# A change to a kernel

A Trainium2 kernel in raw Bass. Each change is traced through the code before it is run; then its result is given, and at the end why.

## The inputs

From the reference program:

~~~python
D_MODEL = 1024
BATCH = 1
SEQ = 256
DEPTH = 4
DEC_BATCH = 8
DEC_SEQ = 1
PAST_LEN = 2048
PAGE_SIZE = 128
N_MIXERS = 3
D_FF = 4 * D_MODEL
RMS_EPS = 1e-6
NEG_BIG = -1e30
GDN_HEADS = 8
GDN_DK = D_MODEL // GDN_HEADS
GDN_DV = D_MODEL // GDN_HEADS
GDN_KEY = GDN_HEADS * GDN_DK
GDN_VAL = GDN_HEADS * GDN_DV
GDN_CONV_CH = 2 * GDN_KEY + GDN_VAL
GDN_IN = GDN_CONV_CH + GDN_VAL + 2 * GDN_HEADS
CONV_W = 4
GDN_CHUNK = 64
ML_HEADS = 4
ML_DV = D_MODEL // ML_HEADS
ML_DK = ML_DV // 2
ML_IN = ML_HEADS * (2 * ML_DK + ML_DV) + D_MODEL + 2 * ML_HEADS
ML_CHUNK = 64
GATE_CAP = 15.0
RW_HEAD = 64
RW_HEADS = D_MODEL // RW_HEAD
RW_DECAY_LORA = 64
RW_A_LORA = 64
RW_GATE_LORA = 160
RW_GN_EPS = 64e-5
N_GDN_LAYERS = (DEPTH + 2) // 3
N_MLSTM_LAYERS = (DEPTH + 1) // 3
N_RWKV_LAYERS = DEPTH // 3
kernel_name = "hybrid_gdn_mlstm_rwkv7_decode_step"
~~~

The reference program's inputs, by name, type and shape:

~~~text
x_prompt: float32 [1, 256, 1024]
x_sample: float32 [8, 1, 1024]
state_gdn_conv: float32 [2, 8, 3, 3072]
state_gdn_S: float32 [2, 8, 8, 128, 128]
state_mlstm_C: float32 [1, 8, 4, 128, 256]
state_mlstm_n: float32 [1, 8, 4, 128]
state_mlstm_m: float32 [1, 8, 4]
state_rwkv_shift: float32 [1, 8, 1024]
state_rwkv_S: float32 [1, 8, 16, 64, 64]
norm_mix: float32 [4, 1024]
norm_ffn: float32 [4, 1024]
norm_final: float32 [1024]
gdn_w_in: float32 [2, 1024, 4112]
gdn_conv_w: float32 [2, 3072, 4]
gdn_a_log: float32 [2, 8]
gdn_dt_bias: float32 [2, 8]
gdn_norm_w: float32 [2, 128]
gdn_w_out: float32 [2, 1024, 1024]
ml_w_in: float32 [1, 1024, 3080]
ml_b_if: float32 [1, 8]
ml_norm_w: float32 [1, 1024]
ml_w_out: float32 [1, 1024, 1024]
rw_mu: float32 [1, 6, 1024]
rw_w_rkv: float32 [1, 3, 1024, 1024]
rw_w_o: float32 [1, 1024, 1024]
rw_w0: float32 [1, 1024]
rw_w1: float32 [1, 1024, 64]
rw_w2: float32 [1, 64, 1024]
rw_a0: float32 [1, 1024]
rw_a1: float32 [1, 1024, 64]
rw_a2: float32 [1, 64, 1024]
rw_g1: float32 [1, 1024, 160]
rw_g2: float32 [1, 160, 1024]
rw_k_k: float32 [1, 1024]
rw_k_a: float32 [1, 1024]
rw_r_k: float32 [1, 16, 64]
rw_lnx_w: float32 [1, 1024]
rw_lnx_b: float32 [1, 1024]
ffn_w1: float32 [4, 1024, 4096]
ffn_w2: float32 [4, 4096, 1024]
~~~

## The kernel

This version passes the check below. Parts that the changes do not touch are left out, as marked.

~~~python
import concourse.bass as bass
from concourse import mybir
from contextlib import ExitStack
import math
F32 = mybir.dt.float32
F32R = mybir.dt.float32r
ALU = mybir.AluOpType
ACT = mybir.ActivationFunctionType
AX = mybir.AxisListType
P = 128
D = 1024
KT = D // P
SEQ = 256
NS = 8
T = SEQ + NS
C = 128
FF = 4 * D
DEPTH = 4
GH = 8
MH = 4
RH = 16
UNIT = 256
# ... lines 23 to 29 left out
ML_SCALE = P ** -0.5
RMS_EPS = 1e-6
# ... lines 32 to 43 stand in the diff
class Slots:
    def __init__(self, parts):
        self.parts = parts
# ... lines 47 to 50 left out
        self.hi, self.lo = hi, lo
# ... lines 52 to 55 left out
        self.waited, self.given, self.handed = {}, {}, {}
        self.tiles = self.units = self.parts = 0
    def seen(self, sem, n=1):
        self.waited[sem] = self.waited.get(sem, 0) + n
        return self.waited[sem]
    def up(self, sem, n=1):
        self.given[sem] = self.given.get(sem, 0) + n
        return n
    def own(self, sem):
        return self.given.get(sem, 0)
    def expect(self, sem, n=1):
        self.handed[sem] = self.handed.get(sem, 0) + n
        return self.handed[sem]
def flat(ap, n):
    names = "abcd"[:len(ap.shape)]
    v = ap.rearrange(" ".join(names) + " -> (" + " ".join(names) + ")")
    return v.rearrange("(r n) -> r n", n=n)
def hybrid_trunk(nc, a, o):
    ctx = ExitStack()
    with ctx:
# ... lines 76 to 80 left out
        hn = sb("hn", [P, KT, T])
        acts = sb("acts", [P, 8 * KT, T])
        ring = sb("ring", [P, RING, KT, UNIT])
        st = sb("st", [P, 64, P])
# ... lines 85 to 87 left out
        ones = sb("ones", [P, P])
        upper = sb("upper", [P, P])
        negm = sb("negm", [P, P])
        vec1 = sb("vec1", [P, P])
        vec2 = sb("vec2", [P, 58])
# ... lines 93 to 101 left out
        rstd = sb("rstd", [P, 2, T])
# ... lines 103 to 121 left out
        ps = [four_banks[:, 512 * i:512 * (i + 1)] for i in range(4)]
# ... lines 123 to 160 left out
        ms_ev = semaphore("ms_ev")
        on_ev = semaphore("on_ev")
        osq_ok = semaphore("osq_ok")
        rT_ev = semaphore("rT_ev")
# ... lines 165 to 167 left out
        sq_ok = semaphore("sq_ok")
# ... lines 169 to 186 left out
        rstd_ok = semaphore("rstd_ok")
# ... lines 188 to 192 left out
        gdn_ev = semaphore("gdn_ev")
# ... lines 194 to 214 left out
        x_upd = semaphore("x_upd")
# ... lines 216 to 234 left out
        sw_ev = semaphore("sw_ev")
        mx_ev = sw_ev
        vec_ok = semaphore("vec_ok")
# ... lines 238 to 262 left out
        lin_rdy = semaphore("lin_rdy")
        whi_ok = semaphore("whi_ok")
        wlo_ok = semaphore("wlo_ok")
        hnh_ok = semaphore("hnh_ok")
        hnl_ok = semaphore("hnl_ok")
# ... lines 268 to 274 left out
        ms_mm = semaphore("ms_mm")
        on_mm = semaphore("on_mm")
        rT_mm = semaphore("rT_mm")
# ... lines 278 to 300 left out
        rg_mm = semaphore("rg_mm")
        shT_mm = semaphore("shT_mm")
        sw_mm = semaphore("sw_mm")
        vec_T = semaphore("vec_T")
# ... lines 305 to 330 left out
        crow_in = semaphore("crow_in")
# ... lines 332 to 336 left out
        vec_in = semaphore("vec_in")
        wba_in = semaphore("wba_in")
        x_in = semaphore("x_in")
# ... lines 340 to 356 left out
        qs_ok = semaphore("qs_ok")
# ... lines 358 to 363 left out
        taps_ok = semaphore("taps_ok")
# ... lines 365 to 378 left out
        ssq_ok = qs_ok
# ... lines 380 to 386 left out
        ac_step = semaphore("ac_step")
        dv_step = semaphore("dv_step")
        po_step = semaphore("po_step")
        w_in = [semaphore(f"w_in{n}") for n in range(RING)]
        def A(i, n=1):
            return acts[:, 8 * i:8 * (i + n), :]
        QK6, AT6 = (A(5).rearrange("p a b -> p (a b)")[:, D * i:D * (i + 1)].rearrange("p (m c) -> p m c", m=16)
                    for i in range(2))
        QS = A(6).rearrange("p a b -> p (a b)")[:, 0:2 * D].rearrange("p (h t) -> p h t", h=GH)
# ... lines 396 to 407 left out
        def rowbuf(i, nrow, ncol):
            return acts[0:nrow, 8 * i:, :].rearrange("p a b -> p (a b)")[:, 0:ncol]
# ... lines 410 to 443 left out
        early = A(2).rearrange("p a b -> p (a b)")[:, 4 * T:8 * T]
# ... lines 445 to 467 left out
        lo = [rt(T) for _ in range(2)]
# ... lines 469 to 487 left out
        SW_BANK, DOT_BANK, CT_BANKS, MVV_BANK = 4, 5, (6, 6), 7
# ... lines 489 to 495 left out
        def on(name, shape, base, tiles=0):
            return nc.alloc_sbuf_tensor_at(name, shape, F32R, offset=place[base] + 4 * T * tiles)
        w_mlp = on("w_mlp", [P, SPLITS, 2, KT, P], "st")
        w_gdn = on("w_gdn", [P, SPLITS, 2, KT, P], "tri")
        w_mlstm = on("w_mlstm", [P, SPLITS, 2, KT, P], "acts", 4 * KT)
# ... lines 501 to 506 stand in the diff
        krow_r, vrow_r = (nc.alloc_sbuf_tensor_at(n, [P, 2 * P], F32R, offset=place["rows"] + 4 * (T + NS) * i)
                          for i, n in enumerate(("krow_r", "vrow_r")))
        gout_hi = on("gout_hi", [P, KT, T], "acts", 3 * KT)
        w_gout = Slots([nc.alloc_sbuf_tensor_at(f"w_gout{n}", [P, 2, KT, P], F32R, offset=place["acts"] + 8 * D * n) for n in range(3)]
                       + [nc.alloc_sbuf_tensor_at("w_gout3", [P, 2, KT, P], F32R, offset=place["vk"])])
# ... lines 512 to 536 left out
        y_part = rstd[:, 0, 0:8].rearrange("p (t u) -> p t u", t=2)
        ys_part = rstd[0:NS, 0, 8:10]
        y_rs, ys_rs = rstd[:, 0, 10:12], rstd[0:NS, 0, 12:13]
# ... lines 540 to 545 stand in the diff
        def lora_units():
# ... lines 547 to 558 left out
        def split_units(w, n_cols, space, kch=1):
            for n in range(n_cols // UNIT):
                for kc in range(kch):
                    src = w[kc * D:(kc + 1) * D, n * UNIT:(n + 1) * UNIT].rearrange("(k p) n -> p k n", p=P)
# ... lines 563 to 565 left out
        def key_units(w):
            assert len(units) % RING + KT // UT <= RING
            for n in range(KT // UT):
                src = w[:, n * UNIT:(n + 1) * UNIT].rearrange("(k p) n -> p k n", p=P)
# ... lines 570 to 573 left out
        def value_units(w):
            for n in range(KT // UT):
                src = w[:, n * UNIT:(n + 1) * UNIT].rearrange("(k p) n -> p k n", p=P)
# ... lines 577 to 583 left out
        def linear_units(w, n_cols):
            for n in range(n_cols // UNIT):
                src = w[:, n * UNIT:(n + 1) * UNIT].rearrange("(k p) n -> p k n", p=P)
# ... lines 587 to 608 left out
        for n, (copies, _) in enumerate(units):
# ... lines 610 to 628 left out
        def _(sp):
            for t in range(2):
                sp.dma_start(rowbuf(1 + t, P, D), a["x_prompt"][0, t * P:(t + 1) * P, :]).then_inc(x_in, 16)
            sp.dma_start(rowbuf(3, NS, D), a["x_sample"][:, 0, :]).then_inc(x_in, 16)
            def small_vectors():
# ... lines 634 to 640 stand in the diff
                    for q in range(NP):
                        sp.wait_ge(su_ev, 3 + q)
                        sp.dma_start(o["rS_s"][0, :, 2 * q:2 * q + 2].rearrange("s h v k -> (h v) s k"), rS[:, q]).then_inc(
                            ss_out, 16)
                for j, first in enumerate(gdn_out):
                    if n == first + RING:
                        for i in range(GH):
                            h = OUTER[i][0]
                            sp.wait_ge(op_ev, 48 * j + 2 * i + 2)
                            sp.dma_start(o["gdn_S_s"][j, :, h].rearrange("s k v -> k s v"),
                                         st[:].rearrange("p (s h) d -> p h s d", h=GH)[:, h]).then_inc(ss_out, 16)
                if n >= RING:
                    used, value = units[n - RING][1]
                    sp.wait_ge(used, value)
# ... lines 655 to 661 stand in the diff
                sp.wait_ge(yg_ok, 6 + t)
                sp.dma_start(o["y_p"][0, t * P:(t + 1) * P, :], y_row[:, t, :]).then_inc(y_out, 16)
            sp.wait_ge(yg_ok, 9)
            sp.dma_start(o["y_s"][:, 0, :], ys_row).then_inc(y_out, 16)
        @block.tensor
        def _(pe):
            count = Counts()
            last_read = {}
            def mm(out, lhsT, rhs, start=True, stop=True):
                return nc.tensor.matmul(out, lhsT, rhs, start=start, stop=stop)
            def tp(out, in_):
                n = in_.shape[0]
                return nc.tensor.transpose(out, in_, ident[0:n, 0:n])
# ... lines 675 to 678 left out
            def norm(sq, summed=0, b=7, entry=False):
                pe.wait_ge(*last_read[b])
                if summed:
                    pe.wait_ge(ssq_ok, count.seen(ssq_ok))
                    last = mm(ps[b][:, 0:T], ones[:], sq[:, 0, :], True, summed == KT)
                    count.seen(sq_ok, summed)
                for k in range(summed, KT):
                    if entry and k == KT - 1:
                        keep_busy(5, 192)
                    pe.wait_ge(sq_ok, count.seen(sq_ok))
                    last = mm(ps[b][:, 0:T], ones[:], sq[:, k, :], k == 0, k == KT - 1)
                last.then_inc(ms_mm, count.up(ms_mm))
                last_read[b] = ms_ev, count.expect(ms_ev)
                if entry:
                    keep_busy(5, *[256] * 6, 128)
# ... lines 694 to 712 left out
            def abreast(hi, lo, evac, ready, banks):
                base = count.tiles
                pe.wait_ge(wlo_ok, count.parts + UT)
                for t in range(UT):
                    pe.wait_ge(*last_read[(base + t) % banks])
                for k in range(KT):
                    pe.wait_ge(ready, count.seen(ready))
                    for t in range(UT):
                        part = count.parts + t
                        w_hi, w_lo = (parts[part][3][:, part % SPLITS, i] for i in range(2))
                        out = ps[(base + t) % banks][:, 0:T]
                        mm(out, w_hi[:, k, :], hi[:, k, :], k == 0, False)
                        mm(out, w_hi[:, k, :], lo[:, k, :], False, False)
                        last = mm(out, w_lo[:, k, :], hi[:, k, :], False, k == KT - 1)
                        if k == KT - 1:
                            last.then_inc(lin_rdy, count.up(lin_rdy))
                for t in range(UT):
                    done = evac(t)
                    last_read[(base + t) % banks] = done, count.expect(done)
                count.parts += UT
                count.tiles += UT
# ... lines 734 to 740 stand in the diff
                for u in range(1 if paired else 0, n_cols // UNIT):
                    for kc in range(kch):
# ... lines 743 to 774 left out
            def out_tile(n):
                pe.wait_ge(*last_read[(count.tiles + n) % 8])
                pe.wait_ge(wlo_ok, count.parts + n + 1)
                part = count.parts + n
# ... lines 779 to 808 left out
            def invert64(fill, x_, m_, z_, w_):
# ... lines 810 to 813 left out
                for l in range(LEVELS64):
# ... lines 815 to 843 left out
                    for h in range(2):
                        pe.wait_ge(Q_ev, count.seen(Q_ev))
                        pe.wait_ge(P_ev, count.seen(P_ev))
                        banks = (2 * h, 2 * h + 1)
# ... lines 848 to 860 left out
            def gdn(j):
# ... lines 862 to 870 stand in the diff
                    pe.wait_ge(crow_in, count.seen(crow_in, 16))
                    for h in range(2):
                        b = 4 + h
# ... lines 874 to 879 stand in the diff
                    pe.wait_ge(g_ok, count.seen(g_ok))
# ... lines 881 to 886 left out
                def cumulate_decays():
# ... lines 888 to 898 left out
                def sum_squares():
                    pe.wait_ge(l2sq_ok, count.seen(l2sq_ok))
                    b = 6
                    pe.wait_ge(*last_read[b])
                    for h in range(GH):
                        hot = ehot[:, 31 - h:63 - h]
                        mm(ps[b][64:96, 0:T], hot, A(5, 2)[:, GH + h, :], h == 0, h == GH - 1)
                        mm(ps[b][96:128, 0:T], hot, A(5, 2)[:, h, :], h == 0, h == GH - 1)
                    pe.wait_ge(kqs_ok, count.seen(kqs_ok))
                    mm(ps[b][:, T:T + GH * NS], ones[:], qk_s).then_inc(sums_mm, count.up(sums_mm))
                    last_read[b] = smp_ok, count.expect(smp_ok)
# ... lines 910 to 930 left out
                def decay_exponents():
# ... lines 932 to 951 left out
                    gram(1, 6)
# ... lines 953 to 960 stand in the diff
                    pe.wait_ge(st_in, count.seen(st_in, 16))
# ... lines 962 to 1700 left out
            def final_rows(u):
                for n in (2 * u, 2 * u + 1):
                    pe.wait_ge(*last_read[(y_tile + n) % 8])
                    for t in range(2):
                        at = t * 2 * P + n % 2 * P
                        last = tp(y_bank(2 * u)[:, at:at + P], x[:, n, t * P:(t + 1) * P])
                last.then_inc(y_mm, count.up(y_mm))
                if u % 2:
# ... lines 1709 to 1751 stand in the diff
                split_linear(h1_split[:, 0], h1_split[:, 1], D, x_upd, h1_ok, kch=4,
                             hooks={1: lambda: final_rows(0), 2: lambda: final_rows(1)} if i == DEPTH - 1 else {2: shift_states} if i == 1 else ())
# ... lines 1754 to 1756 left out
        def _(ac):
            count = Counts()
            def act(out, in_, f, bias=0.0, scale=1.0):
                return nc.scalar.activation(out, in_, f, bias=bias, scale=scale)
            def exp_ln_table():
                nc.scalar.preload_act_table_set("natural_log_exp_and_others")
            def c(i, n=P):
                return cst[0:n, i:i + 1]
            def rsqrt(out, tmp, in_, eps, scale, evac, done, exp_bias=None, power=-0.5):
                act(tmp, in_, ACT.Ln, bias=eps, scale=scale).then_inc(evac, count.up(evac))
# ... lines 1767 to 1796 stand in the diff
                    if k == KT - 2:
                        for _ in range(LEAD):
                            weight_hi()
                    ac.wait_ge(x_upd, count.seen(x_upd))
                    act(hn_split[:, 0, k, :], x[:, k, :], ACT.Copy, scale=vec1[:, V_MIX + KT + k:V_MIX + KT + k + 1]).then_inc(
# ... lines 1802 to 1814 left out
            def weight_hi():
                n, t, _, space = parts[count.parts]
                ac.wait_ge(w_in[n % RING], 16 * wloads[n])
                if count.parts >= SPLITS:
                    used, value = parts[count.parts - SPLITS][2]
                    ac.wait_ge(used, value)
                act(space[:, count.parts % SPLITS, 0], ring[:, n % RING, :, t * P:(t + 1) * P],
                    ACT.Copy).then_inc(whi_ok, count.up(whi_ok))
                count.parts += 1
            def gate_weights_hi(n):
                ac.wait_ge(wba_in, count.seen(wba_in, 64))
                act(wb_cut(wb_hi[:], n), wb_cut(wb_raw, n), ACT.Copy).then_inc(hnh_ok, count.up(hnh_ok))
            def mixer_hi(hi, weights=()):
                for k in range(KT):
                    ac.wait_ge(hn_ok, count.seen(hn_ok))
                    act(hi[:, k, :], hn[:, k, :], ACT.Copy).then_inc(hnh_ok, count.up(hnh_ok))
                    if k in weights:
                        weight_hi()
# ... lines 1833 to 1880 left out
            def invert64(fill, x_, z_):
# ... lines 1882 to 1889 left out
                for l in range(LEVELS64):
# ... lines 1891 to 1895 left out
                    for h in range(2):
                        if l:
                            new_half(x_ if l < LEVELS64 - 1 else z_, h)
# ... lines 1899 to 1909 stand in the diff
                    ac.wait_ge(gabs_ok, count.seen(gabs_ok))
                    gates = (slice(0, GH), slice(32, 32 + GH))
                    for r in gates:
# ... lines 1913 to 1918 left out
                def silu_tile(n):
# ... lines 1920 to 1922 left out
                    if n < 16:
                        ac.wait_ge(ac_step, count.own(ac_step))
                        act(A(5, 2)[:, n, 0:SEQ].rearrange("p (a b t) -> p a b t", a=2, b=2), to, ACT.Square)
# ... lines 1926 to 1933 stand in the diff
                            ac.wait_ge(ac_step, count.own(ac_step) - 1)
# ... lines 1935 to 1943 stand in the diff
                    if n == 19:
                        ac.wait_ge(sconv_ok, count.seen(sconv_ok))
                        act(acts[:, 0:16, SEQ:T], acts[:, 0:16, SEQ:T], ACT.Silu).then_inc(qks_ok, count.up(qks_ok))
                        ac.wait_ge(qks_ok, count.own(qks_ok))
                        act(A(5, 2)[:, 0:16, SEQ:T], acts[:, 0:16, SEQ:T], ACT.Square).then_inc(l2sq_ok, count.up(l2sq_ok))
# ... lines 1949 to 1962 left out
                    if n in (29, 30):
                        ac.wait_ge(da_ok, count.seen(da_ok, 2))
                        part = AT6 if n == 29 else QK6
# ... lines 1966 to 2047 left out
                weight_hi()
                weight_hi()
# ... lines 2050 to 2055 stand in the diff
                    ac.wait_ge(mbias_ok, count.seen(mbias_ok))
                    ac.wait_ge(mgate_mm, count.seen(mgate_mm))
# ... lines 2058 to 2144 left out
                weight_hi()
# ... lines 2146 to 2151 stand in the diff
                    act(A(dst)[:, n, :], ps[(count.tiles - 1) % 8][:, 0:T], f,
                        bias=0.0 if bias is None else vec2[:, bias + n:bias + n + 1]).then_inc(rk_ev, count.up(rk_ev))
# ... lines 2154 to 2286 left out
                def square(q):
                    ac.wait_ge(cent_mm, count.seen(cent_mm))
                    act(A(7)[:, q, :], ps[4 + q % 2][:, 0:T], ACT.Square).then_inc(gsq_ok, count.up(gsq_ok))
# ... lines 2290 to 2315 left out
                out_projection(2)
# ... lines 2317 to 2331 stand in the diff
                mlp(i)
            count.seen(x_upd, KT)
# ... lines 2334 to 2338 left out
            for t in range(2):
                part = y_row[:, t, 0:6 * P]
# ... lines 2341 to 2344 left out
        def _(dv):
            count = Counts()
            def tt(out, in0, in1, op):
                return nc.vector.tensor_tensor(out, in0, in1, op)
# ... lines 2349 to 2352 left out
            def stt(out, in0, s, op0, in1, op1):
# ... lines 2354 to 2362 stand in the diff
                    if hi is not None and k > 1:
# ... lines 2364 to 2378 stand in the diff
                tt(h1[:, n % 2, :], ps[(count.tiles - 1) % 8][:, 0:T], rstd[:, 1, :], ALU.mult).then_inc(dv_step, count.up(dv_step))
                dv.wait_ge(dv_step, count.own(dv_step))
                tt(x[:, n, :], x[:, n, :], h1[:, n % 2, :], ALU.add).then_inc(x_upd, count.up(x_upd))
# ... lines 2382 to 2392 left out
            def weight_lo():
                n, t, _, space = parts[count.parts]
                count.parts += 1
                dv.wait_ge(whi_ok, count.parts)
                hi, lo = (space[:, (count.parts - 1) % SPLITS, i] for i in range(2))
                tt(lo, ring[:, n % RING, :, t * P:(t + 1) * P], hi, ALU.subtract).then_inc(
                    wlo_ok, count.up(wlo_ok))
            def gate_weights_lo(n):
                dv.wait_ge(hnh_ok, count.seen(hnh_ok))
                tt(wb_cut(wb_lo[:], n), wb_cut(wb_raw, n), wb_cut(wb_hi[:], n), ALU.subtract).then_inc(hnl_ok, count.up(hnl_ok))
            def mixer_lo_tile(hi, k):
                dv.wait_ge(hnh_ok, count.seen(hnh_ok))
                tt(mixer_lo[:, k, :], hn[:, k, :], hi[:, k, :], ALU.subtract).then_inc(hnl_ok, count.up(hnl_ok))
            def split_lo(i, k):
                if k == 6 and i == 1:
                    dv.wait_ge(ml_out, prompt_stores(i))
# ... lines 2409 to 2414 stand in the diff
                    hn_split[:, 0, k, :], ALU.subtract).then_inc(hnl_ok, count.up(hnl_ok))
# ... lines 2416 to 2423 left out
            def mlp(i):
# ... lines 2425 to 2435 left out
                for n in range(FF // P):
                    if i == 0 and n == FF // P - LEAD:
                        gate_weights_lo(MH)
                        for k in range(KT - 2):
# ... lines 2440 to 2445 stand in the diff
                    if n % 8 >= 6:
                        if n == 6:
                            dv.wait_ge(rstd_ok, count.seen(rstd_ok))
                        scaled_residual_tile(2 * (n // 8) + n % 8 - 6)
                        if i == 0 and n >= FF // P - 2:
# ... lines 2451 to 2456 stand in the diff
                    if i == DEPTH - 1 and n in (18, 26):
                        final_gain(n // 8 - 2)
                    if n < FF // P - LEAD:
# ... lines 2460 to 2479 left out
            def invert64(fill, x_, w_):
                for l in range(LEVELS64):
                    for h in range(2):
# ... lines 2483 to 2486 left out
                        else:
                            tt(x_[:, 8 * h:8 * h + 8, :], bc(ids[:], 8, 1), mats8(h), ALU.subtract).then_inc(Q_ev, count.up(Q_ev))
                        if (l, h) in fill:
                            fill[l, h]()
                    for h in range(2):
# ... lines 2492 to 2504 stand in the diff
                    dv.wait_ge(gate_mm, count.seen(gate_mm))
                    ts(rows[ga, 3, 0:T], ps[6][ga, 0:T], gp[:, 1:2], ALU.add)
# ... lines 2507 to 2519 left out
                def sample_conv(a0, a1):
                    copy(swin[:, a0:a1, :, 3], tail[:, 3:, a0:a1].rearrange("p s n -> p n s")).then_inc(dv_step, count.up(dv_step))
                    dv.wait_ge(dv_step, count.own(dv_step))
                    tt(swin[:, a0:a1], swin[:, a0:a1], bc(cw[:, a0:a1], NS, 2), ALU.mult).then_inc(dv_step, count.up(dv_step))
                    dv.wait_ge(dv_step, count.own(dv_step))
                    nc.vector.tensor_reduce(acts[:, a0:a1, SEQ:T], swin[:, a0:a1], AX.X, ALU.add).then_inc(
                        sconv_ok, count.up(sconv_ok))
# ... lines 2527 to 2533 stand in the diff
                        last = stt(y, src[:, 0:SEQ - lag], cw[:, n, tap:tap + 1], ALU.mult, y, ALU.add)
                        if tap < 2:
                            last.then_inc(dv_step, count.up(dv_step))
                            dv.wait_ge(dv_step, count.own(dv_step))
# ... lines 2538 to 2552 stand in the diff
                        tt(glm[0:2 * GH, :].rearrange("p (c h) -> p c h", c=4), bc(RG[0:2 * GH, HD - 1:SEQ:HD], GH, 2),
# ... lines 2554 to 2556 left out
                    if n == 21:
# ... lines 2558 to 2564 stand in the diff
                    dv.wait_ge(spread_mm, count.seen(spread_mm))
                    tt(part[:, 8 * half:8 * half + 8, :], mats8(b), negC[:, 8 * half:8 * half + 8, :], ALU.add).then_inc(
# ... lines 2567 to 2702 left out
                def raw_tile(n):
                    dv.wait_ge(lin_rdy, count.tiles + n + 1)
                    tt(acts[:, n, :], ps[n % 4][:, 0:T], rstd[:, 1, :], ALU.mult).then_inc(mx_ev, count.up(mx_ev))
# ... lines 2706 to 2917 left out
            def rwkv(j):
# ... lines 2919 to 3143 left out
                        output_lo(3)
                for k in range(4, KT):
# ... lines 3146 to 3175 stand in the diff
            dv.wait_ge(y_mm, count.seen(y_mm))
            dv.wait_ge(osqr_ok, count.seen(osqr_ok))
            nc.vector.tensor_reduce(y_rs, y_part, AX.X, ALU.add).then_inc(yg_ok, 1)
            dv.wait_ge(rstd_ok, count.seen(rstd_ok))
# ... lines 3180 to 3190 left out
        def _(po):
            count = Counts()
            gp_ = nc.gpsimd
            def load(dst, src, done):
                po.dma_start(dst, src).then_inc(done, count.up(done, 16))
# ... lines 3196 to 3313 left out
            def sum_squares(sq, n):
                po.wait_ge(sq_ok, count.seen(sq_ok))
                for k in range(1, n):
                    po.wait_ge(sq_ok, count.seen(sq_ok))
                    if k > 1:
                        po.wait_ge(po_step, count.own(po_step))
                    last = gp_.tensor_tensor(sq[:, 0, :], sq[:, 0, :], sq[:, k, :], ALU.add)
                    if k < n - 1:
                        last.then_inc(po_step, count.up(po_step))
                last.then_inc(ssq_ok, count.up(ssq_ok))
                count.seen(sq_ok, KT - n)
            def load_gdn(i):
# ... lines 3326 to 3328 left out
                for q in range(2):
                    for n in range(2):
                        load(wb_at[:, n, q], a["gdn_w_in"][j][4 * P * n:4 * P * (n + 1), 4 * D + GH * (1 - q):4 * D + GH * (2 - q)].rearrange(
                            "(k p) n -> p k n", p=P), wba_in)
                load(gp[:, 0:1], a["gdn_a_log"][j].rearrange("(h a) -> h a", a=1), gp_in)
                load(gp[:, 1:2], a["gdn_dt_bias"][j].rearrange("(h a) -> h a", a=1), gp_in)
                load(cw[:], a["gdn_conv_w"][j].rearrange("(n p) t -> p n t", p=P), cw_in)
                if i:
# ... lines 3337 to 3343 stand in the diff
                po.wait_ge(mrow_ok, count.seen(mrow_ok))
                load(o["m_p"][0, 0].rearrange("(h a) -> h a", a=1), rows[0:MH, 2, 0:1], ml_out)
                for s in range(NS):
                    load(o["m_s"][0, s].rearrange("(h a) -> h a", a=1), rows[0:MH, 2, SEQ + s:SEQ + s + 1], ml_out)
# ... lines 3348 to 3371 left out
            def rwkv(j):
# ... lines 3373 to 3377 left out
                for n in range(4):
                    part = rST[:, 2 * n:2 * n + 2].rearrange("p q m (h v) -> p (q m h) v", h=2)
# ... lines 3380 to 3396 left out
            def load_rwkv(i):
                po.wait_ge(x_upd, 16 * i)
                load(shin, a["state_rwkv_shift"][0], shin_in)
                sum_squares(hn, KT - 2)
                po.wait_ge(x_upd, 16 * i + KT)
# ... lines 3402 to 3408 stand in the diff
                    masks()
                (gdn, mlstm, rwkv)[i % 3](i // 3)
                sum_squares(A(7), KT)
            po.wait_ge(x_upd, 16 * DEPTH - KT)
# ... lines 3413 to 3448 left out
~~~

## The check

Each version is built for the chip and then run in the instruction-level simulator with its race detector on. The run must end, and the outputs must be finite and agree with the reference within bounds. A version can fail by a data race, a semaphore race, a deadlock, NaN or inf, wrong values, a read of memory that it has not written, or a refusal by the build. The simulator fills memory that was never written with NaN and refuses most reads of bytes that still belong to an earlier tile.

## Change 1, to the kernel above

~~~diff
--- before.py
+++ after.py
@@ -32,12 +32,12 @@
 RW_GN_EPS = 64e-5
 LN_DK = math.log(P)
 RW_LN_SHIFT = 10.0 * math.log(2.0)
-VEC_LOADS = 13
+VEC_LOADS = 8
 SPLITS = 4
 LEAD = 3
 EARLY = 2
+AHEAD = 4
 RAW = 4
-SUMMED = 4
 V_MIX, V_FFN, V_FINAL, V_ML, V_MU = 0, 32, 64, 72, 80
 V_W0, V_A0, V_KK, V_KA, V_RK, V_LNW, V_LNB, V_GN = 0, 8, 16, 24, 32, 40, 48, 56
 ONE, EPS, QSCALE, RW_SHIFT, RW_EPS, ZERO = range(6)
@@ -501,6 +501,8 @@
         gdn_hi = on("gdn_hi", [P, KT, T], "acts", 4 * KT)
         mlstm_hi = on("mlstm_hi", [P, KT, T], "acts", 3 * KT)
         mixer_lo = on("mixer_lo", [P, KT, T], "hn")
+        gdn_raw = [(on("raw_hi0", [P, KT, T], "st"), on("raw_lo0", [P, KT, T], "st", KT)),
+                   (on("raw_hi1", [P, KT, T], "acts", KT), on("raw_lo1", [P, KT, T], "acts", 6 * KT))]
         MVM, krow_m, vrow_m = (nc.alloc_sbuf_tensor_at(n, [P, w], F32R, offset=place["tri"] + 4 * at)
                                for n, w, at in (("mvm", NS * 2 * P, 0), ("krow_m", P, 3520), ("vrow_m", 2 * P, 3648)))
         MVS = nc.alloc_sbuf_tensor_at("mvs", [P, 2, D], F32R, offset=place["hn"])
@@ -540,6 +542,12 @@
         gdn_out = []
         units, made = [], {lin_rdy: 0, w_part: 0, lo_mm: 0, wlo_ok: 0}
         parts = []
+        def mlp_part(i, kc):
+            return [part for part in parts if part[3] is w_mlp][2 * i * FF // P + FF // P + 6 * FF // P // 8 + 2 * kc + 1][2]
+        def gdn_part(j, n):
+            return [part for part in parts if part[3] is w_gdn][4 * KT * j + n][2]
+        def vec2_rows():
+            return acts[0:58, 3 * KT + 4, 0:P]
         def release(name, n):
             made[name] += n
             return name, made[name]
@@ -634,7 +642,7 @@
                 at = 0
                 for name, n in (("rw_w0", 8), ("rw_a0", 8), ("rw_k_k", 8), ("rw_k_a", 8), ("rw_r_k", 8), ("rw_lnx_w", 8),
                                 ("rw_lnx_b", 8), ("gdn_norm_w", 2)):
-                    sp.dma_start(rowbuf(0, 58, 2 * P)[:, P:][at:at + n, :], flat(a[name], P)).then_inc(vec_in, 16)
+                    sp.dma_start(vec2_rows()[at:at + n, :], flat(a[name], P)).then_inc(vec_in, 16)
                     at += n
             for n, (copies, _) in enumerate(units):
                 if n == last_back + RING:
@@ -655,7 +663,7 @@
                 for copy in copies:
                     dst, src = copy(ring[:, n % RING])
                     sp.dma_start(dst, src).then_inc(w_in[n % RING], 16)
-                if n == 0:
+                if n == 1:
                     small_vectors()
             for t in range(2):
                 sp.wait_ge(y_ev, t + 1)
@@ -734,7 +742,7 @@
                 count.units += 1
             def split_linear(hi, lo, n_cols, evac, ready, kch=1, hooks=(), banks=8, raw=None, paired=False):
                 if paired:
-                    abreast(hi, lo, evac, ready, banks)
+                    abreast(raw[0], raw[1], evac, ready, banks)
                     for at in (0.5, 0):
                         if at in hooks:
                             hooks[at]()
@@ -862,9 +870,16 @@
                 if j:
                     count.seen(hnl_ok)
                 count.seen(hn_ok, KT)
+                def entry_norm():
+                    if not j:
+                        count.seen(hnl_ok)
+                    norm(hn, KT - 2)
+                def evacuated(n):
+                    if n < RAW:
+                        count.expect(taps_ok)
+                        return mx_ev
+                    return taps_ok if n < 24 else gdn_ev
                 def gates():
-                    if not j:
-                        pe.wait_ge(hnl_ok, count.seen(hnl_ok))
                     gate_products(gdn_hi, 6, gate_mm)
                     last_read[6] = gate_ev, count.expect(gate_ev)
                 def conv_states():
@@ -874,6 +889,9 @@
                         pe.wait_ge(*last_read[b])
                         for n in range(12):
                             last = tp(ps[b][:, 24 * n:24 * n + 24], rowbuf(5, 24, 3 * D)[:, (12 * h + n) * P:(12 * h + n + 1) * P])
+                        if not j and not h:
+                            pe.wait_ge(vec_in, count.seen(vec_in, 16 * VEC_LOADS))
+                            last = tp(ps[b][:, 288:346], vec2_rows())
                         last.then_inc(conv_T, count.up(conv_T))
                         last_read[b] = conv_ev, count.expect(conv_ev)
                 def log_decays_to_columns():
@@ -953,8 +971,8 @@
                 def grams():
                     gram(2, 0)
                     gram(3, 1)
-                split_linear(gdn_hi, mixer_lo, 4 * D, lambda n: taps_ok if n < 24 else gdn_ev, hnl_ok, banks=4, paired=True,
-                             hooks={0.5: gates, 0: conv_states, 3: log_decays_to_columns, 5: cumulate_decays, 11: sum_squares, 13: decay_exponents,
+                split_linear(gdn_hi, mixer_lo, 4 * D, evacuated, hnl_ok, banks=4, raw=gdn_raw[j], paired=not j,
+                             hooks={0.5: entry_norm, 2.5: gates, 4.5: conv_states, 4: log_decays_to_columns, 6: cumulate_decays, 11: sum_squares, 13: decay_exponents,
                                     14: query_exponents, 15: grams})
                 def sample_products():
                     pe.wait_ge(smp_ok, count.seen(smp_ok))
@@ -1709,43 +1727,28 @@
                     for m in range(2 * u - 2, 2 * u + 2):
                         last = tp(y_bank(Y_SMP[u // 2])[0:NS, m % 4 * P:(m % 4 + 1) * P], x[:, m, SEQ:T])
                     last.then_inc(y_mm, count.up(y_mm))
-            def turned_vectors():
-                pe.wait_ge(vec_in, count.seen(vec_in, 16 * VEC_LOADS))
-                b = 0
-                pe.wait_ge(*last_read[b])
-                tp(ps[b][:, 0:P], rowbuf(0, P, P))
-                tp(ps[b][:, P:P + 58], rowbuf(0, 58, 2 * P)[:, P:]).then_inc(vec_T, count.up(vec_T))
-                last_read[b] = vec_ok, count.expect(vec_ok)
-            def first_norm(sq):
-                b = 1
-                pe.wait_ge(*last_read[b])
-                count.seen(sq_ok, SUMMED)
-                for k in range(SUMMED, KT):
-                    if k == KT - 1:
-                        turned_vectors()
-                    pe.wait_ge(sq_ok, count.seen(sq_ok))
-                    if k == KT - 1:
-                        pe.wait_ge(ssq_ok, count.seen(ssq_ok))
-                        mm(ps[b][:, 0:T], ones[:], sq[:, 0, :], False, False)
-                    last = mm(ps[b][:, 0:T], ones[:], sq[:, k, :], k == SUMMED, k == KT - 1)
-                last.then_inc(ms_mm, count.up(ms_mm))
-                last_read[b] = ms_ev, count.expect(ms_ev)
             pe.wait_ge(consts, count.seen(consts))
             for _ in range(3):
-                mm(ps[7][:], ones[:], ones[:, 0:1].broadcast_to([P, 512]))
+                mm(ps[6][:], ones[:], ones[:, 0:1].broadcast_to([P, 512]))
             pe.wait_ge(consts, count.seen(consts))
-            pe.wait_ge(x_in, count.seen(x_in, 48))
+            pe.wait_ge(x_in, count.seen(x_in, 128))
+            tp(ps[7][:, 0:P], rowbuf(0, P, P)).then_inc(vec_T, count.up(vec_T))
+            last_read[7] = vec_ok, count.expect(vec_ok)
             for k in range(KT):
                 b = k
+                if b in last_read:
+                    pe.wait_ge(*last_read[b])
                 for t in range(2):
                     tp(ps[b][:, t * P:(t + 1) * P], rowbuf(1 + t, P, D)[:, k * P:(k + 1) * P])
                 tp(ps[b][:, SEQ:T], rowbuf(3, NS, D)[:, k * P:(k + 1) * P]).then_inc(x_T, count.up(x_T))
                 last_read[b] = x_upd, count.expect(x_upd)
-            first_norm(A(7))
+                if k < KT - 2:
+                    mm(ps[k + 1][:, 0:P], ones[:], ones[:])
+            pe.wait_ge(*last_read[0])
             for _ in range(6):
-                mm(ps[7][:, 0:T], ones[:], A(7)[:, 1, :])
+                mm(ps[0][:, 0:UNIT], ones[:], ones[:, 0:1].broadcast_to([P, UNIT]))
             for i in range(DEPTH):
-                if i > 1:
+                if i == 2:
                     norm(hn, KT - 2, 1, True)
                 (gdn, mlstm, rwkv)[i % 3](i // 3)
                 split_linear(hn_split[:, 0], hn_split[:, 1], FF, relu_ev, hnl_ok, hooks={1: lambda: norm(A(7), KT)})
@@ -1767,30 +1770,48 @@
                 ac.wait_ge(evac, count.own(evac))
                 act(out, tmp, ACT.Exp, bias=exp_bias if exp_bias is not None else 0.0, scale=power).then_inc(
                     done, count.up(done))
-            def norm(sq, i, early=0):
-                if early:
-                    gate_weights_hi(GH)
+            def norm(sq, i):
                 for k in range(KT):
-                    if i == 2 and k >= KT - 2:
+                    if k >= KT - 2:
                         for s in range(3 if k == KT - 2 else 1):
                             key_weights_hi(s if k == KT - 2 else 3)
-                    if early and k == KT - 1:
-                        ac.wait_ge(lin_rdy, count.tiles)
-                        weight_hi()
                     ac.wait_ge(x_upd, count.seen(x_upd))
                     act(sq[:, k, :], x[:, k, :], ACT.Square).then_inc(sq_ok, count.up(sq_ok))
-                for _ in range(1, early):
-                    weight_hi()
                 ac.wait_ge(ms_mm, count.seen(ms_mm))
                 rsqrt(rstd[:, 1, :], rstd[:, 0, :], ps[1][:, 0:T], c(EPS), 1.0 / D, ms_ev, rstd_ok)
-            def first_norm(sq):
-                exp_ln_table()
+            def gdn_entry(j):
+                i = 3 * j
+                raw_hi = gdn_raw[j][0]
+                def raw_tile(k):
+                    act(raw_hi[:, k, :], x[:, k, :], ACT.Copy, scale=vec1[:, V_MIX + KT * i + k:V_MIX + KT * i + k + 1]).then_inc(
+                        hnh_ok, count.up(hnh_ok))
+                def square(k):
+                    act(hn[:, k, :], x[:, k, :], ACT.Square).then_inc(sq_ok, count.up(sq_ok))
+                if j:
+                    gate_weights_hi(GH)
+                    ac.wait_ge(*mlp_part(i - 1, 1))
+                else:
+                    exp_ln_table()
+                    ac.wait_ge(vec_ok, count.seen(vec_ok))
                 for k in range(KT):
+                    if j and k == KT - 2:
+                        for _ in range(EARLY):
+                            weight_hi()
+                    if not j and k == 3:
+                        for _ in range(EARLY):
+                            weight_hi()
                     ac.wait_ge(x_upd, count.seen(x_upd))
-                    act(sq[:, k, :], x[:, k, :], ACT.Square).then_inc(sq_ok, count.up(sq_ok))
-                weight_hi()
+                    raw_tile(k)
+                    if j or k < 3:
+                        square(k)
+                for k in range(3, 0 if j else KT):
+                    square(k)
+                for _ in range(EARLY, AHEAD):
+                    weight_hi()
+                if not j:
+                    gate_weights_hi(GH)
                 ac.wait_ge(ms_mm, count.seen(ms_mm))
-                rsqrt(rstd[:, 1, :], rstd[:, 0, :], ps[1][:, 0:T], c(EPS), 1.0 / D, ms_ev, rstd_ok)
+                rsqrt(rstd[:, 1, :], rstd[:, 0, :], ps[7][:, 0:T], c(EPS), 1.0 / D, ms_ev, rstd_ok)
             def raw_entry():
                 gate_weights_hi(MH)
                 for k in range(KT):
@@ -1899,11 +1920,7 @@
                         if (l, 2 + h) in fill:
                             fill[l, 2 + h]()
             def gdn(j):
-                if not j:
-                    weight_hi()
-                mixer_hi(gdn_hi, (KT // 2,))
-                if not j:
-                    gate_weights_hi(GH)
+                mixer_hi(gdn_hi)
                 def gate_logs():
                     ac.wait_ge(gp_in, count.seen(gp_in, 32))
                     act(gp[:, 2:3], gp[:, 0:1], ACT.Exp)
@@ -1926,8 +1943,12 @@
                 ac.wait_ge(cw_in, 16 * (j + 1))
                 for n in range(32):
                     count.tiles += 1
-                    ac.wait_ge(lin_rdy, count.tiles)
-                    src = ps[n % 4]
+                    if n < RAW:
+                        ac.wait_ge(mx_ev, count.seen(mx_ev))
+                        src = acts[:, 3 * KT + n, :]
+                    else:
+                        ac.wait_ge(lin_rdy, count.tiles)
+                        src = ps[n % 4]
                     if n < 24:
                         act(tail[:, :, n], src[:, SEQ - 3:T], ACT.Copy)
                         if n >= 20:
@@ -1935,9 +1956,9 @@
                         act(stage[:, n % 4, :], src[:, 0:SEQ], ACT.Copy, scale=cw[:, n, 3:4]).then_inc(pre_ok, count.up(pre_ok))
                     else:
                         act(acts[:, n, :], src[:, 0:T], ACT.Copy).then_inc(gdn_ev, count.up(gdn_ev))
-                    if n < 32 - LEAD:
+                    if n < 32 - AHEAD:
                         weight_hi()
-                    if n == 1:
+                    if n == 4:
                         gate_logs()
                     if 2 <= n < 26:
                         silu_tile(n - 2)
@@ -2050,6 +2071,7 @@
                 out_projection(3 * j)
             def mlstm(j):
                 mixer_hi(mlstm_hi, (1, 4, 7))
+                count.seen(mx_ev, RAW)
                 count.seen(gp_in, 32)
                 def gate_caps():
                     nc.scalar.preload_act_table_set("exp_and_others")
@@ -2146,6 +2168,7 @@
                 weight_hi()
                 out_projection(1)
             def rwkv(j):
+                count.seen(sw_ev)
                 def tile(dst, n, f=ACT.Copy, bias=None):
                     count.tiles += 1
                     ac.wait_ge(lin_rdy, count.tiles)
@@ -2317,15 +2340,15 @@
                 ac.wait_ge(rp_out, count.seen(rp_out, 16))
             at = 0
             for w, n in ((a["norm_mix"], 32), (a["norm_ffn"], 32), (a["norm_final"], 8), (a["ml_norm_w"], 8), (a["rw_mu"], 48)):
-                ac.dma_start(rowbuf(0, P, P)[at:at + n, :], flat(w, P)).then_inc(vec_in, 16)
+                ac.dma_start(rowbuf(0, P, P)[at:at + n, :], flat(w, P)).then_inc(x_in, 16)
                 at += n
             for i in range(DEPTH):
-                if i == 0:
-                    first_norm(A(7))
+                if i % 3 == 0:
+                    gdn_entry(i // 3)
                 elif i == 1:
                     raw_entry()
                 else:
-                    norm(hn, i, (0, 0, 0, EARLY)[i])
+                    norm(hn, i)
                 if i % 3 == 2:
                     count.seen(hn_ok, KT)
                 (gdn, mlstm, rwkv)[i % 3](i // 3)
@@ -2354,9 +2377,7 @@
                 return nc.vector.scalar_tensor_tensor(out=out, in0=in0, scalar=s, in1=in1, op0=op0, op1=op1)
             def copy(out, in_):
                 return nc.vector.tensor_copy(out, in_)
-            def norm(g, hi=None, first=False, after={}):
-                if first:
-                    weight_lo()
+            def norm(g, hi=None, after={}):
                 dv.wait_ge(rstd_ok, count.seen(rstd_ok))
                 dv.wait_ge(x_upd, count.own(x_upd))
                 for k in range(KT):
@@ -2364,15 +2385,11 @@
                         mixer_lo_tile(hi, k - 2)
                     stt(hn[:, k, :], x[:, k, :], vec1[:, g + k:g + k + 1], ALU.mult, rstd[:, 1, :], ALU.mult).then_inc(
                         hn_ok, count.up(hn_ok))
-                    if first and k == 1:
-                        weight_lo()
                     if k in after:
                         after[k]()
                 if hi is not None:
                     mixer_lo_tile(hi, KT - 2)
                     mixer_lo_tile(hi, KT - 1)
-                if first:
-                    gate_weights_lo(GH)
             def scaled_residual_tile(n):
                 count.tiles += 1
                 dv.wait_ge(lin_rdy, count.tiles)
@@ -2409,6 +2426,12 @@
                 dv.wait_ge(hnh_ok, count.seen(hnh_ok))
                 stt(hn_split[:, 1, k, :], x[:, k, :], vec1[:, V_FFN + KT * i + k:V_FFN + KT * i + k + 1], ALU.mult,
                     hn_split[:, 0, k, :], ALU.subtract).then_inc(hnl_ok, count.up(hnl_ok))
+            def gdn_raw_lo(j, k):
+                raw_hi, raw_lo_ = gdn_raw[j]
+                at = V_MIX + 3 * KT * j + k
+                dv.wait_ge(hnh_ok, count.seen(hnh_ok))
+                stt(raw_lo_[:, k, :], x[:, k, :], vec1[:, at:at + 1], ALU.mult, raw_hi[:, k, :], ALU.subtract).then_inc(
+                    hnl_ok, count.up(hnl_ok))
             def raw_lo(k):
                 dv.wait_ge(hnh_ok, count.seen(hnh_ok))
                 stt(hn_split[:, 1, k, :], x[:, k, :], vec1[:, V_MIX + KT + k:V_MIX + KT + k + 1], ALU.mult,
@@ -2440,6 +2463,13 @@
                             raw_lo(k)
                         weight_lo()
                         weight_lo()
+                    if i == 2 and n == FF // P - LEAD:
+                        gate_weights_lo(GH)
+                        dv.wait_ge(*mlp_part(i, 2))
+                        for k in range(KT - 2):
+                            gdn_raw_lo(1, k)
+                        for _ in range(EARLY):
+                            weight_lo()
                     if i == 1 and n == FF // P - 2:
                         key_weights_lo(0)
                         key_weights_lo(1)
@@ -2451,6 +2481,8 @@
                             if n == FF // P - 2:
                                 weight_lo()
                             raw_lo(n - FF // P + KT)
+                        if i == 2 and n >= FF // P - 2:
+                            gdn_raw_lo(1, n - FF // P + KT)
                     if i == 1 and n == 26:
                         dv.wait_ge(shT_mm, count.seen(shT_mm))
                         copy(shin_cols, ps[2][:, 0:KT * NS].rearrange("p (k s) -> p k s", k=KT)).then_inc(shT_ev, count.up(shT_ev))
@@ -2492,13 +2524,24 @@
                         if (l, 2 + h) in fill:
                             fill[l, 2 + h]()
             def gdn(j):
+                def raw_tile(n):
+                    dv.wait_ge(lin_rdy, count.tiles + n + 1)
+                    tt(acts[:, 3 * KT + n, :], ps[n][:, 0:T], rstd[:, 1, :], ALU.mult).then_inc(mx_ev, count.up(mx_ev))
+                for _ in range(EARLY, AHEAD):
+                    weight_lo()
+                if not j:
+                    gate_weights_lo(GH)
+                norm(V_MIX + 3 * KT * j, gdn_hi, after={0: lambda: raw_tile(0), 5: lambda: raw_tile(1)})
+                raw_tile(2)
+                weight_lo()
                 def conv_states():
                     for h in range(2):
                         dv.wait_ge(conv_T, count.seen(conv_T))
+                        if not j and not h:
+                            copy(vec2[:], ps[4][:, 288:346])
                         copy(swin[:, 12 * h:12 * h + 12, :, 0:3],
                              ps[4 + h][:, 0:288].rearrange("p (n b j) -> p n b j", b=NS, j=3)).then_inc(
                                  conv_ev, count.up(conv_ev))
-                weight_lo()
                 ga, gb = slice(0, GH), slice(32, 32 + GH)
                 def gates():
                     dv.wait_ge(gp_in, count.seen(gp_in, 32))
@@ -2527,7 +2570,9 @@
                 dv.wait_ge(cw_in, count.seen(cw_in, 16))
                 for n in range(24):
                     dv.wait_ge(pre_ok, count.seen(pre_ok))
-                    src = ps[n % 4]
+                    src = acts[:, 3 * KT + n, :] if n < RAW else ps[n % 4]
+                    if not n:
+                        dv.wait_ge(mx_ev, count.own(mx_ev))
                     for tap in range(3):
                         lag = 3 - tap
                         y = stage[:, n % 4, lag:SEQ]
@@ -2538,15 +2583,18 @@
                     last.then_inc(taps_ok, count.up(taps_ok))
                     weight_lo()
                     if n == 0:
+                        raw_tile(3)
+                        dv.wait_ge(mx_ev, count.own(mx_ev))
+                    if n == 3:
                         gates()
-                    if n == 2:
+                    if n == 5:
                         log_decays()
-                    if n == 4:
+                    if n == 10:
                         conv_states()
-                    if n == 7:
+                    if n == 9:
                         dv.wait_ge(gT_mm, count.seen(gT_mm))
                         copy(gcol[:, :, GH:2 * GH], ps[4][:, 0:16].rearrange("p (a n) -> p a n", a=2)).then_inc(gT_ev, count.up(gT_ev))
-                    if n == 11:
+                    if n == 14:
                         dv.wait_ge(gc_mm, count.seen(gc_mm))
                         copy(RG[0:2 * GH, 0:SEQ], ps[5][0:2 * GH, 0:SEQ]).then_inc(dv_step, count.up(dv_step))
                         dv.wait_ge(dv_step, count.own(dv_step))
@@ -2558,7 +2606,7 @@
                         dv.wait_ge(qks_ok, count.seen(qks_ok))
                         tt(hs8(qk_s), acts[:, 0:8, SEQ:T], acts[:, 8:16, SEQ:T], ALU.mult).then_inc(kqs_ok, count.up(kqs_ok))
                 sample_conv(16, 24)
-                for n in range(24, 31 - LEAD):
+                for n in range(24, 30 - AHEAD):
                     weight_lo()
                 count.tiles += 32
                 def exponents(part, b, half):
@@ -3146,30 +3194,28 @@
                     output_lo(k)
                 count.tiles += 6 * KT
                 residual(2)
-            for k in range(KT):
+            def first_copy(k):
                 dv.wait_ge(x_T, count.seen(x_T))
                 copy(x[:, k, :], ps[k][:, 0:T]).then_inc(x_upd, count.up(x_upd))
-                if 2 <= k <= SUMMED:
-                    sums = A(7)[:, 0, :]
-                    dv.wait_ge(sq_ok, k)
-                    if k > 2:
-                        dv.wait_ge(dv_step, count.own(dv_step))
-                    last = tt(sums, sums, A(7)[:, k - 1, :], ALU.add)
-                    if k < SUMMED:
-                        last.then_inc(dv_step, count.up(dv_step))
-                    else:
-                        last.then_inc(ssq_ok, count.up(ssq_ok))
+            def first_low(k):
+                dv.wait_ge(x_upd, k + 1)
+                gdn_raw_lo(0, k)
             dv.wait_ge(vec_T, count.seen(vec_T))
-            copy(vec1[:], ps[0][:, 0:P])
-            copy(vec2[:], ps[0][:, P:P + 58]).then_inc(vec_ok, count.up(vec_ok))
+            copy(vec1[:], ps[7][:, 0:P]).then_inc(vec_ok, count.up(vec_ok))
+            first_copy(0)
             dv.wait_ge(vec_ok, count.own(vec_ok))
+            for k in range(1, 4):
+                first_copy(k)
+                first_low(k - 1)
+            first_copy(4)
+            first_copy(5)
+            weight_lo()
+            first_copy(6)
+            weight_lo()
+            first_copy(7)
+            for k in range(3, KT):
+                first_low(k)
             for i in range(DEPTH):
-                if i == 3:
-                    for _ in range(EARLY):
-                        weight_lo()
-                    gate_weights_lo(GH)
-                if i % 3 == 0:
-                    norm(V_MIX + KT * i, (gdn_hi, mlstm_hi)[i % 3], i == 0)
                 (gdn, mlstm, rwkv)[i % 3](i // 3)
                 mlp(i)
             final_gain(2)
@@ -3337,7 +3383,10 @@
                     sum_squares(hn, KT - 2)
                     po.wait_ge(x_upd, 16 * i + KT)
                     po.wait_ge(ss_out, state_stores(i - 1))
+                    po.wait_ge(*gdn_part(j, RAW - 1))
                 load(rowbuf(5, 24, 3 * D), a["state_gdn_conv"][j].rearrange("b t c -> (b t) c"), crow_in)
+                if not i:
+                    sum_squares(hn, KT - 2)
                 if i:
                     load(st[:], a["state_gdn_S"][j].rearrange("s h k v -> k (s h) v"), st_in)
             def mlstm(j):
@@ -3402,7 +3451,6 @@
                 po.wait_ge(sts_out, 16 * MH)
                 for s in range(NS):
                     load(rS[:, :, s, :], a["state_rwkv_S"][0, s].rearrange("(q h) v k -> (h v) q k", h=2), rS_in)
-            count.seen(sq_ok, KT)
             for i in range(DEPTH):
                 (load_gdn, load_mlstm, load_rwkv)[i % 3](i)
                 if i == 0:
~~~

### Trace

1. The diff in order.
   - `VEC_LOADS` goes 13→8, `AHEAD=4` is added and `SUMMED` is gone.
   - `gdn_raw` views: layer 0 in `st`, layer 1 in `acts` tiles 8-15 and 48-55.
   - `mlp_part`, `gdn_part` and `vec2_rows` (tile 28) are new; small vectors load after unit 1.
   - `abreast` takes raw operands and is used only for `not j`.
   - PE `gdn`: `entry_norm`, `evacuated`, hooks 0.5, 2.5, 4.5, 4, 6; the `vec2` transpose moves to bank 4.
   - PE start: `vec1` through bank 7, fillers in banks 6, k+1 and 0.
   - ACT: `gdn_entry`, raw tiles read from `acts`, `mx_ev` counts.
   - DVE: `gdn_raw_lo`, `raw_tile`, `first_copy`/`first_low`, and new positions for gates, log decays, `conv_states`, `gT` and `gc`.
   - Pool: `sum_squares` for layer 0 and a `gdn_part` wait.

2. Start-up loads. `x_in` gets 3 DMAs from SP and 5 from ACT, 8·16 = 128, and PE waits for 128. The five vectors fill 32+32+8+8+48 = 128 rows. `vec_in` gets 8·16 = 128, matching `16 * VEC_LOADS`. The `vec2` rows number 7·8+2 = 58. The sample rows use 1024 words from tile 24, and tile 28 starts at word 1056, so they do not meet.

3. Start-up banks. Bank 7 holds `vec1`; for k=7 PE waits on `vec_ok`. The filler at k writes bank k+1 ≤ 6 before PE's own transpose there, and DVE is reading bank k or lower. The last filler waits on `last_read[0]`. No collision is found.

4. Does the raw path balance `hnl_ok`? Layer 0 on DVE: 8 `first_low`, 1 gate, 8 mixer = 17. PE: 8 in `abreast`, 1 in `entry_norm`, and 8 for the later tiles. Layer 1: gate 1, raw 8, mixer 8, with `if j: count.seen(hnl_ok)` taking the first. `hnh_ok` follows the same order on ACT. The wait bodies inside `split_linear` are left out.

5. Is layer 1's raw storage free? One MLP has 64 parts. `mlp_part(2,1)` is down part 27, the last reader of hidden chunk 1 (tiles 8-15 if hi fills tiles 0-31). `mlp_part(2,2)` is down part 29, covering chunk 2's lo tiles 48-55. The `crow_in` load over tiles 40-51 waits on `gdn_part(1, 3)`, the last raw tile. These guards fit. The layer-0 load of `st` is left out.

6. Weight counts. DVE: 2 early, 2 at the `gdn` start, 1 after `raw_tile(2)`, 24 in the loop, 2 in `range(24, 26)` = 31. The old code reached 3+24+4 = 31. ACT: 4+28 = 32. With four slots, part n+4 needs part n used, and ACT runs it after consuming tile n.

7. `mx_ev`. DVE raises it four times per `gdn`, and PE expects it for n<4 while also advancing `taps_ok`. ACT sees 4, then skips 4 in `mlstm`. DVE tile 3 is evacuated at n=0. Banks 0-3 are therefore freed for tiles 4-7 without further taps, so `gates` at DVE n=3 can get its `gate_mm`.

8. Hooks 4.5 and 4 against DVE's order. PE `conv_states` writes banks 4 and 5 and sets `last_read[b] = conv_ev, count.expect(conv_ev)`. The decay transposes land in bank 4 too: DVE reads them with `ps[4][:, 0:16]` after `gT_mm`. DVE used to call `conv_states()` at n=4 and read `gT` at n=7, matching PE hooks 0 then 3. Now `conv_states()` is at n=10 and the `gT_mm` wait is at n=9: the order on DVE is reversed.

9. Which does PE run first? The loop body firing the hooks is left out, but the paired branch shows what it replaces for unit 0: `for at in (0.5, 0)`, with the loop then starting at unit 1. So u.5 belongs to unit u and fires before u: 0.5 inside the unit and 0 at its end. The table lists `4.5: conv_states, 4: log_decays_to_columns` in the same order. Under that reading PE does the convolution transposes after tile 8 and the decay transposes after tile 9.

10. Follow it in numbers for j=0.
   - PE at 4.5 transposes into banks 4 and 5, raises `conv_T` to 2, and `last_read[4]` becomes `conv_ev` ≥ 1.
   - PE finishes tile 9 and enters hook 4. Before overwriting bank 4 it must have `conv_ev` ≥ 1; the other PE blocks do this with `pe.wait_ge(*last_read[b])`, though this body is left out.
   - ACT passes tiles 8 and 9. DVE does the taps for n=9 but cannot get past `dv.wait_ge(gT_mm, ...)`, raised only by the blocked PE transposes.
   - `conv_ev` comes only from DVE's `conv_states()` at n=10, behind that wait.
   - PE waits for DVE and DVE for PE.

11. Could another path break the cycle? Even without the n=9 wait, n=10 needs `pre_ok` for tile 10, which needs ACT's `lin_rdy` for tile 10, which PE issues after hook 4. PE instructions keep their order at this wait. If PE skipped the wait instead, the transposes would overwrite bank 4 before DVE read it. Only if 4 fired before 4.5 would the sequence run: `gT_ev` at n=9, then `conv_ev` at n=10.

12. Other consumers. `cumulate_decays` at hook 6 precedes the DVE wait at n=14, and its bank 5 needs `conv_ev` from n=10. The `vec2` copy reads bank 4 columns 288-345 before `conv_ev`, and columns up to 346 fit a 512-word bank. Neither adds a fault.

13. Weighing. Step 10 is a closed cycle on every schedule in the first GDN layer, resting on the hook order that `(0.5, 0)` indicates. No earlier race or bad read was established. The forecast is a deadlock with PE on `conv_ev` and DVE short of `conv_states()`, with the unseen hook loop as the main doubt.

Verdict before the run: it deadlocks (chance of passing: 27 in 100).

### Result

The version failed with a data race.

~~~text
RaceCondition: Single-core race (core 0)
WRITE(acts) without proper synchronization with prior op WRITE(acts) that updates crow_in to 16, but this WRITE only waited on crow_in >= 0. The prior op is SDMA packets on SWDGE queue 0 (qPoolDynamic) engines 0,1,2,3,4,5,6,7,8,9,10,11 (#7 on engine 0).
Prior Instruction I-22465 :  PL DMACopy out=[dt.float32@acts_set+10560:[[16896, 24], [1, 3072]]] in=[dt.float32@in_state_gdn_conv_dram_set:[[3072, 24], [1, 3072]]] queue=qPoolDynamic mode=Copy oob_is_err=True cce_op=AluOpType.bypass single_packet=False ant_dge_precooked=False  update:S[crow_in]+=16
Current Instruction I-15773 : ACT Activation wait:S[ac_step]>=1 out=[dt.float32@acts_set+10560:[[16896, 128], [1, 256]]] in=[dt.float32@acts_set:[[16896, 128], [1056, 2], [128, 2], [1, 64]], 0, 1, 0] func=ActivationFunctionType.Square 
~~~

## Trying a fix

The message has ACT's first Square write acts tile 40 (10560/264), having waited on ac_step but on nothing behind crow_in. The prior write is Pool's convolution-state load: 24 rows of 3072 words, tiles 40-51. silu_tile(0) runs at ACT n=2. Formerly hook 0 made PE wait for crow_in and read the rows before tile 2's lin_rdy. Hook 4.5, with tiles 0-3 now passed through mx_ev, removes that order. ACT must follow PE's reads, so it waits for both conv_T increments. At 4.5 that wait would deadlock: tile 8 needs tile 4's taps. Hook 0 would deadlock layer 1, whose load waits for gdn_part(1, 3). Hook 2 suits both. DVE's conv_states must also precede its gT_mm wait, mending step 10's bank-4 order.

~~~diff
--- before.py
+++ after.py
@@ -973,5 +973,5 @@
                     gram(3, 1)
                 split_linear(gdn_hi, mixer_lo, 4 * D, evacuated, hnl_ok, banks=4, raw=gdn_raw[j], paired=not j,
-                             hooks={0.5: entry_norm, 2.5: gates, 4.5: conv_states, 4: log_decays_to_columns, 6: cumulate_decays, 11: sum_squares, 13: decay_exponents,
+                             hooks={0.5: entry_norm, 2.5: gates, 2: conv_states, 4: log_decays_to_columns, 6: cumulate_decays, 11: sum_squares, 13: decay_exponents,
                                     14: query_exponents, 15: grams})
                 def sample_products():
@@ -1940,4 +1940,6 @@
                     if n < 16:
                         ac.wait_ge(ac_step, count.own(ac_step))
+                        if not n:
+                            ac.wait_ge(conv_T, count.seen(conv_T, 2))
                         act(A(5, 2)[:, n, 0:SEQ].rearrange("p (a b t) -> p a b t", a=2, b=2), to, ACT.Square)
                 ac.wait_ge(cw_in, 16 * (j + 1))
@@ -2590,5 +2592,5 @@
                     if n == 5:
                         log_decays()
-                    if n == 10:
+                    if n == 4:
                         conv_states()
                     if n == 9:
~~~

The first Square now follows the load and both groups of transposes through conv_T. Hook 2 needs tiles up to 5, whose weights and banks are ready before ACT's new wait. DVE takes the convolution states at n=4 and gT at n=9, in PE's order. The left-out hook loop and other left-out users of banks 4 and 5 are the risk, as is a second race hidden by the first. Chance of passing: 66 in 100.

The patched version failed with a data race.

~~~text
RaceCondition: Single-core race (core 0)
WRITE(acts) without proper synchronization with prior op WRITE(acts) that updates crow_in to 32, but this WRITE only waited on crow_in >= 16. The prior op is SDMA packets on SWDGE queue 0 (qPoolDynamic) engines 0,1,2,3,4,5,6,7,8,9,10,11 (#80 on engine 0).
Prior Instruction I-22933 :  PL DMACopy wait:S[lin_rdy]>=252 out=[dt.float32@acts_set+10560:[[16896, 24], [1, 3072]]] in=[dt.float32@in_state_gdn_conv_dram_set+73728:[[3072, 24], [1, 3072]]] queue=qPoolDynamic mode=Copy oob_is_err=True cce_op=AluOpType.bypass single_packet=False ant_dge_precooked=False  update:S[crow_in]+=16
Current Instruction I-18311 : ACT Activation wait:S[cum_mm]>=4 out=[dt.float32@acts_set+10560:[[16896, 128], [1, 256]]] in=[dt.float32@acts_set:[[16896, 128], [1056, 2], [128, 2], [1, 64]], 0, 1, 0] func=ActivationFunctionType.Square 
~~~

### A second try, on top of the first

The run shows that the first try's patch fell short: layer 0 gets past its Square, and the same race stands in layer 1. The prior write is the j=1 load (+73728), taking crow_in to 32; ACT is ordered only behind 16. The Square's wait reads cum_mm>=4, where the patch put conv_T for a second count of 2. So conv_T is likely another name for cum_mm, also raised outside these transposes, and ACT's 4 is met too early. ACT needs a count that it already tracks. At silu_tile(0) count.tiles is base+3, so count.tiles + 4 is tile 6's lin_rdy, which PE issues after hook 2. Tile 6 needs weight part 6, made by ACT at n=2 before the Square and by DVE at n=1, so no cycle forms.

~~~diff
--- before.py
+++ after.py
@@ -1941,5 +1941,5 @@
                         ac.wait_ge(ac_step, count.own(ac_step))
                         if not n:
-                            ac.wait_ge(conv_T, count.seen(conv_T, 2))
+                            ac.wait_ge(lin_rdy, count.tiles + 4)
                         act(A(5, 2)[:, n, 0:SEQ].rearrange("p (a b t) -> p a b t", a=2, b=2), to, ACT.Square)
                 ac.wait_ge(cw_in, 16 * (j + 1))
~~~

lin_rdy of tile 6 follows the crow_in wait and all of the row reads in both layers, whatever names share a semaphore. Banks 0-2 are free through mx_ev, and tile 6's weights and operands come before the wait on both engines. The risk is a left-out condition in the tile loop, or a later fault in layer 1's raw storage or the state loads that this race hid. Chance of passing: 73 in 100.

The patched version passed the check.

The pass confirms that `lin_rdy` for tile 6 orders both layers' first Square behind the load and PE's reads; the patch was not run on a chip. It is a cure and keeps the raw path. ACT gives up squaring before tile 6, and PE the later hook 4.5. A full count of `conv_T` would also do. Its sharing with `cum_mm` and the hook loop are guesses at left-out lines, and DVE's n=4 was not tested alone.

## Why change 1 failed

A write over loaded rows must be ordered after the load, here by a wait chain to the DMA's full count, which is what the message reports missing, and after the last reader, which the code shows missing. Before the change PE's hook 0 stood ahead of the matmul that ACT waited for.

The second run adds a rule: a wait for at least a count does not order an instruction behind the awaited work if increments that the wait did not count can meet it first. Such an increment is harmless when it is ordered after the wait or after the increments that the wait counted. Layer 1's Square had a wait that earlier increments could meet.

A chip would be harmed. With hook 4.5 placed as in step 9, code order shows it even if the DMA lands early: PE's tile 8 needs bank 0 freed by tap 4, after ACT's squares of tiles 0 and 1, so the transposes at 4.5 read overwritten rows (not run).

The trace in hindsight. Step 5 is where the trace missed it. It placed the load over "tiles 40-51" and checked only who used those bytes before the load, never who writes them next. Step 8 saw `conv_states` move but followed only its PSUM banks, and step 12 closed "Other consumers" without the SBUF source rows. ACT's `if n < RAW:` with its `mx_ev` wait, beside `if 2 <= n < 26:`, set against `4.5: conv_states`, shows the missing order. Step 13's statement that no earlier race was established reports only what the trace had looked at.

The deadlock of steps 8 to 11 is neither confirmed nor refuted: the first run stopped at an earlier access, and the first try already changed the order. The reversal on DVE, `gT_mm` at n=9 before `conv_states()` at n=10, is real in the text; the closed cycle rests, as step 13 says, on an inferred hook order. The patched version does not have it: hook 2 precedes hook 4 on PE, and n=4 precedes n=9 on DVE.

To carry over. When a hook that waits on a load and reads its rows moves later, list every engine that next writes those SBUF rows. Check that each one's wait still leads back through that reader, especially if the same change also replaces the writer's wait. Before adding a wait, check in every layer that its count includes every increment that can come before the awaited ones.
